# A change to a kernel

A Trainium2 kernel in raw Bass. Each change is traced through the code before it is run; then its result is given, and at the end why.

## The inputs

From the reference program:

~~~python
D_MODEL = 1024
BATCH = 1
SEQ = 256
DEPTH = 1
HEAD_DIM = 64
DSA_GROUPS = ((128, 1), (512, 4), (2048, 16))
DSA_HEADS_PER_GROUP = 4
DSA_HEADS = DSA_HEADS_PER_GROUP * len(DSA_GROUPS)
MOBA_HEADS = 8
MOBA_BLOCK = 256
MOBA_TOPK = 3
MOBA_Q_CHUNK = 64
D_FF = ((8 * D_MODEL // 3 + 127) // 128) * 128
DSA_WIDTH = DSA_HEADS * HEAD_DIM
MOBA_WIDTH = MOBA_HEADS * HEAD_DIM
DSA_OUT = DSA_HEADS_PER_GROUP * HEAD_DIM
IN_WIDTH = 3 * DSA_WIDTH + 3 * MOBA_WIDTH + 2 * D_MODEL
EPS = 1e-6
NEG = -1e30
f32 = jnp.float32
DEPTH_2 = 2
N_Q_A = 16
N_KV_A = 2
GROUP_A = N_Q_A // N_KV_A
WINDOW = 128
BLOCK = 128
N_H_B = 16
ROT_DIM = HEAD_DIM // 4
ROPE_THETA = 500000.0
D_FF_2 = -(-8 * D_MODEL // (3 * 256)) * 256
N_MIXERS = 2
N_A = (DEPTH_2 + 1) // 2
N_B = DEPTH_2 // 2
QKV_A = (N_Q_A + 2 * N_KV_A) * HEAD_DIM
QKV_B = 3 * N_H_B * HEAD_DIM
_drawn_inputs = setup_inputs
def setup_inputs(seed=0):
    out = dict(first_inputs(seed))
    for name, value in second_inputs(seed + 1).items():
        if name != "x":
            out[name + "_2"] = value
    return out
def setup_inputs(seed=0):
    import zlib
    import numpy as np
    out = dict(_drawn_inputs(seed))
    spreads = {}
    factors = {'norm_ffn1': 5.695,
     'norm_mix': 6.612,
     'norm_ffn2': 7.26,
     'norm_final': 2.768,
     'ada_b_2': 3.764,
     'norm1_g_2': 4.204,
     'q_norm_a_2': 8.0,
     'k_norm_a_2': 8.0,
     'sinks_a_2': 32.297,
     'norm2_g_2': 6.08}
    for name, (base, spread) in spreads.items():
        noise = np.random.default_rng([zlib.crc32(name.encode()), seed]).standard_normal(out[name].shape)
        drawn = base * np.exp(spread * noise) if base else spread * noise
        out[name] = __import__('jax').numpy.asarray(drawn.astype(out[name].dtype))
    for name, factor in factors.items():
        out[name] = (out[name] * factor).astype(out[name].dtype)
    return out
~~~

## The kernel

This version passes the check below. Parts that the changes do not touch are left out, as marked.

~~~python
from contextlib import ExitStack
import numpy as np
import concourse.bass as bass
from concourse import mybir
F32 = mybir.dt.float32
F32R = mybir.dt.float32r
I32 = mybir.dt.int32
ALU = mybir.AluOpType
ACT = mybir.ActivationFunctionType
AX = mybir.AxisListType
P = 128
T = 256
D = 1024
C = D // P
# ... lines 15 to 18 left out
RING = 5
EXTRA = 2
AHEAD = 4
UNIT = 2048
HALF = D // 2
# ... lines 24 to 34 left out
BASE, TOTAL = {}, 0
# ... lines 36 to 38 left out
def plan_slots():
# ... lines 40 to 44 left out
    slot, before, count = [], [], []
# ... lines 46 to 65 left out
SLOT, HELD, LOADS = plan_slots()
EXTRA_FIRST = min(u for u in range(BASE["ffn1"], TOTAL) if SLOT[u] >= RING)
H_BASE, _t = {}, 0
for _name, _n in [("norm0", 16), ("norm1", 16), ("y1", 6), ("merged", 8), ("norm2", 16), ("norm4", 16),
                  ("y2", 4), ("norm5", 16), ("norm6", 16), ("y3", 8), ("norm7", 16)]:
    H_BASE[_name] = _t
    _t += _n
X_STAGES = ["ffn0", "w_out", "ffn1", "wo_a", "ffn2", "wo_b", "ffn3"]
X_BASE = {name: 4 * i for i, name in enumerate(X_STAGES)}
# ... lines 75 to 77 left out
ROOT = {(_n, _t): i for i, (_n, _t) in enumerate(
# ... lines 79 to 141 left out
def program(nc, inp, out):
    with ExitStack() as ctx:
        def sb(name, shape, dt=F32):
            return ctx.enter_context(nc.sbuf_tensor(name, shape, dt))
        def sem(name):
            return ctx.enter_context(nc.semaphore(name))
        ring_at = (nc.sbuf_base + 31) // 32 * 32
        raw_main = sb("raw", [P, RING, UNIT])
        lo_main = nc.alloc_sbuf_tensor_at("w_lo", [P, RING, UNIT], F32R, offset=ring_at)
        hi_main = sb("w_hi", [P, RING, UNIT], F32R)
# ... lines 152 to 156 left out
        gate = sb("gate", [P, 2, D])
# ... lines 158 to 161 left out
        cond = sb("cond", [P, C])
# ... lines 163 to 189 left out
        xn = overlay("xn", 56 * T, [P, 2, D])
# ... lines 191 to 207 left out
        raw = [raw_main[:, i, :] for i in range(RING)] + [t[:, :] for t in raw_extra]
        w_lo = [lo_main[:, i, :] for i in range(RING)] + [t[:, :] for t in lo_extra]
        w_hi = [hi_main[:, i, :] for i in range(RING)] + [t[:, :] for t in hi_extra]
        ps = ctx.enter_context(nc.psum_tensor("ps", [P, 8, 512], F32))
# ... lines 212 to 219 left out
        def half(h):
            return slice(h * HALF, (h + 1) * HALF)
        w_loaded = [sem(f"w_loaded{i}") for i in range(RING + EXTRA)]
        first_loaded = [sem(f"first_loaded{i}") for i in range(4)]
        first_hi, first_lo = sem("first_hi"), sem("first_lo")
        ada_loaded = [sem(f"ada_loaded{i}") for i in range(ADA_SLOTS)]
        hi_ready, lo_ready, unit_done = sem("hi_ready"), sem("lo_ready"), sem("unit_done")
        ada_used = sem("ada_used")
        ident_in, const_in, dist_in, mask2_in = sem("ident_in"), sem("const_in"), sem("dist_in"), sem("mask2_in")
        x_loaded, vec_loaded = [sem(f"x_loaded{i}") for i in range(2)], sem("vec_loaded")
        cond_in, sinks_in, pos_in, final_in = sem("cond_in"), sem("sinks_in"), sem("pos_in"), sem("final_in")
        gate_in = [sem(f"gate_in{i}") for i in range(2)]
        cond_ready, zero_set = sem("cond_ready"), sem("zero_set")
        x_new, x_mul, x_final = sem("x_new"), sem("x_mul"), sem("x_final")
        sq_ready, std_ready, rstd_ready, xn_ready = sem("sq_ready"), sem("std_ready"), sem("rstd_ready"), sem("xn_ready")
# ... lines 235 to 241 stand in the diff
        gates_ready, merge_a, merge_b, merge_m = sem("gates_ready"), sem("merge_a"), sem("merge_b"), sem("merge_m")
        rope_v, rope_s, rope_a = sem("rope_v"), sem("rope_s"), sem("rope_a")
        stored = sem("stored")
        A = [{n: sem(f"at_{n}") for n in ("scores", "moved", "max", "nmax", "exp", "rcp", "probs", "turned", "copied",
                                          "pv", "out")}]
        G = {n: sem(f"gq_{n}") for n in ("unit0", "square", "sum", "log", "root", "gained", "spun", "tok", "keyed", "scaled",
                                         "values", "turn", "turned", "scores", "front", "below", "sink", "exp", "flip",
                                         "copied", "pv", "den", "rec", "y", "yturn", "ones")}
        S = {n: sem(f"st_{n}") for n in ("z", "zm", "abs", "e", "ln", "sp", "c", "ex", "a", "pv", "out")}
        block = ctx.enter_context(nc.Block())
        def wait(eng, s, n):
            if n > 0:
                eng.wait_ge(s, n)
        def ffn_gate(f, p):
            return BASE[f"ffn{f}"] + (0 if p == 0 else 3 * p - 1)
# ... lines 257 to 264 stand in the diff
            if f == 0 and (p, t) == (1, 0):
                return 3
            return p if f > 0 and p < 2 else t
        def hid_count(f, p, t):
            first = {(0, 0): 0, (1, 0): 1, (0, 1): 2, (1, 1): 3} if f > 0 else {}
# ... lines 270 to 285 left out
        def _(sp):
            def load(u):
# ... lines 288 to 292 left out
                if u == BASE["ffn2"] + 1:
                    sp.wait_ge(G["turn"], 6)
                    sp.wait_ge(G["sum"], 6)
                elif u == BASE["ffn2"] + 2:
                    sp.wait_ge(G["pv"], 16)
                elif u == EXTRA_FIRST:
                    sp.wait_ge(h_lo, H_BASE["merged"] + 8)
                elif u == BASE["ffn3"] + 1:
                    sp.wait_ge(S["pv"], 8)
                wait(sp, unit_done, HELD[u] + 1)
                sp.dma_start(raw[SLOT[u]], inp["w"][u]).then_inc(w_loaded[SLOT[u]], 16)
            sp.dma_start(const[:, 0:P], inp["const"][:, 0:P]).then_inc(ident_in, 16)
            sp.dma_start(vecs[:, :], inp["vecs"]).then_inc(vec_loaded, 16)
            load(0)
            sp.dma_start(x[:, 1, :], inp["x"].rearrange("(t p) d -> p t d", p=P)[:, 1, :]).then_inc(x_loaded[1], 16)
            for u in range(1, TOTAL):
                if u == BASE["ffn1"] + 8:
                    sp.wait_ge(h_lo, H_BASE["merged"])
                    sp.dma_start(final_g[:, :], inp["final_g"].partition_broadcast(P)).then_inc(final_in, 16)
                    sp.wait_ge(A[0]["moved"], 8)
                    sp.dma_start(const[:, C_DIST:C_DIST + 2 * SEG], inp["masks"]).then_inc(mask2_in, 16)
                if u == BASE["ffn2"] + 8:
                    sp.wait_ge(x_new, X_BASE["wo_a"] + 4)
                    sp.dma_start(gate[:, 0, :], inp["ada_b"][1][2 * D:3 * D].partition_broadcast(P)) \
                        .then_inc(gate_in[0], 16)
                if u == BASE["ffn3"]:
                    sp.wait_ge(x_new, X_BASE["ffn2"] + 4)
# ... lines 320 to 329 stand in the diff
            pool.wait_ge(w_loaded[4], 16)
            for n in range(ADA_UNITS):
                q, k = n // C, n % C
                w = inp[f"ada_w_{q // 6}"].rearrange("(p k) n -> p k n", p=P)
                wait(pool, ada_used, n - ADA_SLOTS + 1)
                pool.dma_start(ada_raw[:, n % ADA_SLOTS, :], w[:, k, (q % 6) * D:(q % 6 + 1) * D]) \
                    .then_inc(ada_loaded[n % ADA_SLOTS], 16)
        @block.scalar
        def _(act):
# ... lines 339 to 341 left out
            act.dma_start(cond[:, :], inp["c"].rearrange("(p k) -> p k", k=C)).then_inc(cond_in, 16)
            def late_inputs():
# ... lines 344 to 348 left out
                for i, q in enumerate(GATE):
                    act.dma_start(gate[:, i, :], inp["ada_b"][0][q * D:(q + 1) * D].partition_broadcast(P)) \
                        .then_inc(gate_in[i], 16)
            def hi(u):
                if u >= TOTAL:
                    return
                act.wait_ge(w_loaded[SLOT[u]], LOADS[u])
                act.activation(w_hi[SLOT[u]], raw[SLOT[u]], ACT.Copy).then_inc(hi_ready, 1)
            tables = []
# ... lines 358 to 364 stand in the diff
                    act.wait_ge(x_final, 2 * t + 2)
                else:
# ... lines 367 to 372 stand in the diff
            def norm_hi(n, t, h):
                for c in range(4 * h, 4 * h + 4):
                    if n in UNSHIFTED:
                        act.wait_ge(tx_done, TX_BASE[n] + 2 * t + h + 1)
                        src = ps[:, 4 + 2 * t + h, (c % 4) * P:(c % 4 + 1) * P]
                        act.activation(h_hi_t[:, c, tok(t)], src, ACT.Copy, scale=vec_t[:, 8 * n + c:8 * n + c + 1]) \
                            .then_inc(h_hi, 1)
                    else:
                        act.wait_ge(h_mod, HM_BASE[n] + C * t + c + 1)
                        act.activation(h_hi_t[:, c, tok(t)], xn[:, t, c * P:(c + 1) * P], ACT.Copy).then_inc(h_hi, 1)
            def ffn(f, n, then):
                late = f < 2
                def silu(p, t):
                    if t == 0:
                        act.wait_ge(gu0_done, f * PAIRS + p + 1)
                    else:
                        act.wait_ge(unit_done, ffn_gate(f, p) + 2)
                    if p == 0 and late:
                        act.wait_ge(rstd_ready, ROOT[2 * f, t] + 1)
                    if p > 0:
                        act.wait_ge(hid_done, hid_count(f, p - 1, t))
                    i = ROOT[2 * f, t] if late else 0
                    act.activation(silu_g[:, t, :], ps[:, gu_bank(f, p, t), 0:T], ACT.Silu,
                                   scale=rstd[:, i:i + 1] if late else 1.0).then_inc(silu_done, 1)
                def hid_hi_of(p, cols, count):
                    act.wait_ge(hidT_done, count)
                    act.activation(hid_hi[:, p % 2, cols], ps[:, 2, cols], ACT.Copy).then_inc(hidhi_done, 1)
                def pair(p):
                    ug, ud = ffn_gate(f, p), ffn_down(f, p - 1)
                    if p > 0:
                        hid_hi_of(p - 1, slice(0, 2 * T), hidT_count(f, p - 1) + 1)
                    hi(ug + AHEAD)
                    silu(p, 0)
                    silu(p, 1)
                    hi(ug + 1 + AHEAD)
                    if p > 0:
# ... lines 409 to 415 stand in the diff
                    silu(0, 0)
                    norm_hi(n, 1, 0)
                    norm_hi(n, 1, 1)
                    hi(u0 + AHEAD)
                    silu(1, 0)
                    hi(u0 + 1 + AHEAD)
                    silu(0, 1)
                    hi(u0 + 2 + AHEAD)
                    hid_hi_of(0, slice(0, 2 * T), hidT_count(f, 0) + 1)
                    silu(1, 1)
                    hi(u0 + 3 + AHEAD)
                    hi(u0 + 4 + AHEAD)
                for p in range(2, PAIRS - 1):
                    pair(p)
# ... lines 430 to 476 left out
            def split_hi(name, src, n, s, count):
                act.wait_ge(s, count)
                for c in range(n):
                    act.activation(h_hi_t[:, y_tile(n, c), :], src(c), ACT.Copy).then_inc(h_hi, 1)
            def copy_out(stage, j, bank, tile, function=ACT.Copy):
                u = BASE[stage] + j
                act.wait_ge(unit_done, u + 1)
# ... lines 484 to 487 left out
            def copy_wide(stage, t, g, tile):
                if t == 0:
                    act.wait_ge(value_done, 2 * (stage == "qkv_b") + g + 1)
                else:
                    act.wait_ge(unit_done, BASE[stage] + 2 * g + 2)
                act.activation(qkv[:, tile:tile + 4, tok(t)], ps[:, 2 * t + g, :].rearrange("p (e n) -> p e n", e=4),
                               ACT.Copy).then_inc(proj_out, 1)
            def copy_values(stage, j, bank, tile):
                u = BASE[stage] + j
                act.wait_ge(unit_done, u + 1)
# ... lines 498 to 501 left out
            def attention(k, jobs):
                a = A[k]
                def exps(j):
                    joint, segs, _ = jobs[j]
# ... lines 506 to 661 left out
            def gqa():
                u0, v0 = BASE["qkv_a"], BASE["wo_a"]
                def squares(e):
# ... lines 665 to 668 left out
                    else:
                        act.wait_ge(unit_done, u0 + last + 1)
                    wait(act, G["sum"], (0, 1, 0, 3, 2, 4)[e])
                    if o is None:
                        act.activation(qk_sq[:, t, 0:2, :], ps[:, 3 * t, 0:P].rearrange("p (h d) -> p h d", h=2),
                                       ACT.Square).then_inc(G["square"], 1)
                        act.activation(v_one[:, t, :, 0:HD], ps[:, 3 * t, P:T].rearrange("p (h d) -> p h d", h=2),
                                       ACT.Copy).then_inc(G["values"], 1)
# ... lines 677 to 694 left out
                def copy_probs(i):
# ... lines 696 to 699 left out
                    act.activation(prob_a[:, i % 3, 0:n, :], ps[:, bank, 0:n * P].rearrange("p (m n) -> p m n", m=n),
                                   ACT.Copy).then_inc(G["copied"], 1)
# ... lines 702 to 714 left out
                def y_hi(k):
                    t, o = k // 2, k % 2
                    act.wait_ge(G["yturn"], k + 1)
                    act.activation(h_hi_t[:, 4 * o:4 * o + 4, tok(t)], ps[:, 0, :].rearrange("p (m n) -> p m n", m=4),
                                   ACT.Copy).then_inc(h_hi, 1)
# ... lines 720 to 784 left out
                norm_root(5, 0)
                copy_probs(15)
                y_hi(3)
                norm_hi(5, 0, 0)
                norm_hi(5, 0, 1)
                hi(v0 + 6)
                hi(v0 + 7)
                norm_root(5, 1)
                load_table(ACT.Silu)
# ... lines 794 to 816 stand in the diff
            copy_wide("w_in", 0, 0, 12)
            hi(BASE["w_in"] + 4)
            copy_wide("w_in", 0, 1, 26)
            copy_wide("w_in", 1, 0, 12)
            hi(BASE["w_in"] + 5)
# ... lines 822 to 825 left out
            for n in range(PASS, 23):
                u = BASE["w_in"] + n
                if n == 22:
                    act.wait_ge(unit_done, u + 1)
# ... lines 830 to 841 left out
            for c in range(C):
                act.wait_ge(merge_m, c // 2 + 1)
                act.activation(h_hi_t[:, c, :], qkv[:, 30 + c, :], ACT.Copy).then_inc(h_hi, 1)
# ... lines 845 to 852 left out
        def _(dve):
            V = nc.vector
            def lo(u):
                if u >= TOTAL:
                    return
                dve.wait_ge(hi_ready, u + 1)
                V.tensor_tensor(w_lo[SLOT[u]], raw[SLOT[u]], w_hi[SLOT[u]].bitcast(F32), ALU.subtract) \
                    .then_inc(lo_ready, 1)
            def ada(n):
# ... lines 862 to 869 left out
                else:
                    dve.wait_ge(ada_used, n)
                    V.scalar_tensor_tensor(acc, ada_raw[:, n % ADA_SLOTS, :], cond[:, k:k + 1], acc, ALU.mult,
                                           ALU.add).then_inc(ada_used, 1)
            def mod_job(q, h):
# ... lines 875 to 883 left out
                part = slice(8 * kind + 4 * h, 8 * kind + 4 * h + 4)
# ... lines 885 to 888 left out
                V.tensor_tensor(mod[:, layer, part], mod[:, layer, part], bias, ALU.add).then_inc(mod_bias, 1)
                if kind in SCALE and h == 1:
                    which = SCALE.index(kind)
                    dve.wait_ge(mod_bias, 8 * layer + 4 * which + 4)
                    V.scalar_tensor_tensor(mod_g[:, layer, which, :], mod[:, layer, 8 * kind:8 * kind + 8], 1.0,
                                           vec_t[:, 32 + 8 * layer + 16 * which:40 + 8 * layer + 16 * which], ALU.add,
                                           ALU.mult).then_inc(modg_done, 1)
            def add_to_x(stage, t, h, factor=None, gated=None):
                last_unit = BASE[stage] + dict(STAGES)[stage] - 1
                if t == 1 and h == 1:
                    dve.wait_ge(unit_done, last_unit + 1)
                else:
                    dve.wait_ge(acc_done, ACC_BASE[stage] + 2 * t + h + 1)
                dst, src = x[:, t, half(h)], ps[:, 4 + 2 * t + h, :]
                if gated is not None:
                    i, count = gated
                    V.tensor_tensor(xn[:, t, half(h)], src, gate[:, i, half(h)], ALU.mult).then_inc(x_mul, 1)
                    dve.wait_ge(x_mul, 4 * count + 2 * t + h + 1)
                    V.tensor_tensor(dst, dst, xn[:, t, half(h)], ALU.add).then_inc(x_new, 1)
                elif factor is not None:
# ... lines 909 to 914 stand in the diff
                V.reciprocal(rstd[:, i:i + 1], std[:, i:i + 1]).then_inc(rstd_ready, 1)
                if n in LATE:
                    return
                dve.wait_ge(rstd_ready, i + 1)
                for h in range(2):
                    if n == 3:
                        if t == 0 and h == 0:
                            dve.wait_ge(final_in, 16)
                        V.scalar_tensor_tensor(x[:, t, half(h)], x[:, t, half(h)], rstd[:, i:i + 1],
                                               final_g[:, half(h)], ALU.mult, ALU.mult).then_inc(x_final, 1)
                    else:
                        V.tensor_scalar(xn[:, t, half(h)], x[:, t, half(h)], rstd[:, i:i + 1], None, ALU.mult) \
# ... lines 927 to 931 left out
            def norm_mul(n, t, h):
                gain, shift = shifted[n]
                dve.wait_ge(tx_done, TX_BASE[n] + 2 * t + h + 1)
                for c in range(4 * h, 4 * h + 4):
                    V.tensor_scalar(xn[:, t, c * P:(c + 1) * P], turned_x(t, h, c), gain[:, c:c + 1], shift[:, c:c + 1],
                                    ALU.mult, ALU.add).then_inc(h_mod, 1)
            def norm_sub(n, t, h):
                for c in range(4 * h, 4 * h + 4):
                    dve.wait_ge(h_hi, h_count(n, t, c))
                    V.tensor_tensor(h_lo_t[:, c, tok(t)], xn[:, t, c * P:(c + 1) * P],
                                    h_hi_t[:, c, tok(t)].bitcast(F32), ALU.subtract).then_inc(h_lo, 1)
            def norm_lo(n, t, h):
                if n not in UNSHIFTED:
                    norm_mul(n, t, h)
                    norm_sub(n, t, h)
                    return
                dve.wait_ge(h_hi, h_count(n, t, 4 * h + 3))
                for c in range(4 * h, 4 * h + 4):
                    V.scalar_tensor_tensor(h_lo_t[:, c, tok(t)], turned_x(t, h, c), vec_t[:, 8 * n + c:8 * n + c + 1],
                                           h_hi_t[:, c, tok(t)].bitcast(F32), ALU.mult, ALU.subtract) \
                        .then_inc(h_lo, 1)
            def ffn(f, n, then, factor=None, gated=None):
                late = f < 2
                def hidden(p, t):
                    i = ROOT[2 * f, t] if late else 0
                    if t == 0:
                        dve.wait_ge(gu0_done, f * PAIRS + p + 1)
                    else:
                        dve.wait_ge(unit_done, ffn_gate(f, p) + 2)
                    dve.wait_ge(silu_done, hid_count(f, p, t))
                    if p > 1:
                        dve.wait_ge(hidT_done, hidT_count(f, p - 2) + 1)
                    up = ps[:, gu_bank(f, p, t), T:2 * T]
                    if late:
                        V.scalar_tensor_tensor(hid[:, p % 2, t, :], up, rstd[:, i:i + 1], silu_g[:, t, :],
                                               ALU.mult, ALU.mult).then_inc(hid_done, 1)
                    else:
                        V.tensor_tensor(hid[:, p % 2, t, :], silu_g[:, t, :], up, ALU.mult).then_inc(hid_done, 1)
                def hid_lo_of(p, cols, count):
                    dve.wait_ge(hidhi_done, count)
                    V.tensor_tensor(hid_lo[:, p % 2, cols], ps[:, 2, cols], hid_hi[:, p % 2, cols].bitcast(F32),
                                    ALU.subtract).then_inc(hidlo_done, 1)
# ... lines 974 to 976 left out
                def pair(p):
                    ug, ud = ffn_gate(f, p), ffn_down(f, p - 1)
                    units = ada_of_pair(f * PAIRS + p)
                    if p > 0:
                        hid_lo_of(p - 1, slice(0, 2 * T), hidT_count(f, p - 1) + 1)
                    lo(ug + AHEAD)
                    hidden(p, 0)
                    hidden(p, 1)
                    for k in units[0:2]:
                        ada(k)
                    lo(ug + 1 + AHEAD)
                    for k in units[2:3]:
                        ada(k)
                    if p > 0:
                        lo(ud + AHEAD)
                    for k in units[3:4]:
                        ada(k)
# ... lines 994 to 1003 stand in the diff
                    norm_lo(n, 1, 0)
                    norm_lo(n, 1, 1)
                    lo(u0 + AHEAD)
                    hidden(1, 0)
                    lo(u0 + 1 + AHEAD)
                    hidden(0, 1)
                    lo(u0 + 2 + AHEAD)
                    hid_lo_of(0, slice(0, 2 * T), hidT_count(f, 0) + 1)
                    hidden(1, 1)
                    lo(u0 + 3 + AHEAD)
                    lo(u0 + 4 + AHEAD)
                for p in range(2, PAIRS - 1):
                    pair(p)
# ... lines 1017 to 1072 left out
            def split_lo(name, src, n, tiles=None):
                for c in range(n) if tiles is None else tiles:
                    dve.wait_ge(h_hi, H_BASE[name] + c + 1)
# ... lines 1076 to 1078 left out
            def attention(k, jobs):
                a = A[k]
                def front(j):
                    joint, segs, _ = jobs[j]
# ... lines 1083 to 1101 left out
                    V.tensor_scalar(stat[:, b, 4:8], stat[:, b, 0:4], -0.125, None, ALU.mult).then_inc(a["nmax"], 1)
                def back(j):
                    joint, segs, _ = jobs[j]
# ... lines 1105 to 1109 left out
                    if joint:
                        V.tensor_scalar(soft[:, b, 0:n, 0:P], soft[:, b, 0:n, 0:P], stat[:, b, 0:1], None, ALU.mult)
                        V.tensor_scalar(soft[:, b, 0:n, P:SEG], soft[:, b, 0:n, P:SEG], stat[:, b, 2:3], None,
                                        ALU.mult).then_inc(a["probs"], 1)
# ... lines 1114 to 1120 left out
            def merge():
                def gated(b, first, bank, s):
# ... lines 1123 to 1125 left out
                def parts(b):
                    for c in (2 * b, 2 * b + 1):
                        dve.wait_ge(h_hi, H_BASE["merged"] + c + 1)
                        V.tensor_tensor(h_lo_t[:, c, :], qkv[:, 30 + c, :], h_hi_t[:, c, :].bitcast(F32),
                                        ALU.subtract).then_inc(h_lo, 1)
                dve.wait_ge(gates_ready, 1)
                dve.wait_ge(proj_out, 23)
                dve.wait_ge(unit_done, BASE["w_up"] + 1)
# ... lines 1134 to 1137 left out
                for b in range(4):
                    if b < 3:
                        dve.wait_ge(up_done, b + 1)
                    else:
                        dve.wait_ge(unit_done, BASE["w_up"] + 3)
# ... lines 1143 to 1145 left out
                    V.tensor_tensor(qkv[:, 30 + 2 * b:32 + 2 * b, :], qkv[:, 30 + 2 * b:32 + 2 * b, :],
                                    qkv[:, 38 + 2 * b:40 + 2 * b, :], ALU.add).then_inc(merge_m, 1)
# ... lines 1148 to 1151 left out
            def angles():
# ... lines 1153 to 1159 left out
                count = [0]
# ... lines 1161 to 1177 left out
                half = 3.1415925
# ... lines 1179 to 1340 left out
            def stick():
# ... lines 1342 to 1349 left out
                def softplus(j):
                    dve.wait_ge(S["ln"], j + 1)
                    V.scalar_tensor_tensor(sp_buf[:, j % 2], z_bufs[j % 4][:, :, :], 0.0, sp_buf[:, j % 2],
                                           ALU.max, ALU.add).then_inc(S["sp"], 1)
                def exponent(j):
                    dve.wait_ge(S["c"], j + 1)
                    z = z_bufs[j % 4][:, :, :]
                    V.tensor_tensor(z, z, ps[:, 2:4, 0:SEG], ALU.subtract).then_inc(S["ex"], 1)
                def y_lo(j):
                    dve.wait_ge(h_hi, H_BASE["y3"] + j + 1)
# ... lines 1360 to 1407 left out
                add_to_x("wo_b", 0, 0, None, (0, 2))
                add_to_x("wo_b", 0, 1, None, (0, 2))
# ... lines 1410 to 1414 left out
                norm_sub(7, 0, 0)
                norm_sub(7, 0, 1)
                add_to_x("wo_b", 1, 0, None, (0, 2))
                add_to_x("wo_b", 1, 1, None, (0, 2))
                norm_rstd(7, 1)
# ... lines 1420 to 1442 stand in the diff
            dve.wait_ge(dist_in, 16)
            front, back = attention(0, attention_jobs_1())
            for n in range(23):
                t = n - DSA_FIRST
                if 1 <= t <= 8:
# ... lines 1448 to 1464 left out
        def _(pe):
# ... lines 1466 to 1471 left out
            def three_wide(dst, x_hi, x_lo, slot, cols, start, last):
                wh, wl = w_hi[slot][:, cols], w_lo[slot][:, cols]
                TE.matmul(dst, x_hi, wh, start=start, stop=False, skip_group_check=True)
                TE.matmul(dst, x_lo, wh, start=False, stop=False, skip_group_check=True)
                return TE.matmul(dst, x_hi, wl, start=False, stop=last, skip_group_check=True)
            def pair_unit(u, bank, parts=(0, 1)):
                for part in parts:
                    if part == 0:
                        pe.wait_ge(lo_ready, u + 1)
# ... lines 1481 to 1484 left out
                    if part == 1:
                        i.then_inc(unit_done, 1)
            def rows_unit(u, bank, x_hi, x_lo, first, last):
                pe.wait_ge(lo_ready, u + 1)
# ... lines 1489 to 1493 left out
                i.then_inc(unit_done, 1)
            def turn_x(n, t):
                if n == 0:
                    pe.wait_ge(x_loaded[t], 16)
                elif n in LATE:
                    pe.wait_ge(x_new, X_BASE[X_BEFORE_NORM[n]] + 2 * t + 2)
                src = x if n in LATE else xn
                for c in range(C):
                    if n not in LATE and c % 4 == 0:
                        pe.wait_ge(xn_ready, XN_BASE[n] + 2 * t + c // 4 + 1)
                    m = TE.transpose(ps[:, 4 + 2 * t + c // 4, (c % 4) * P:(c % 4 + 1) * P],
                                     src[:, t, c * P:(c + 1) * P], ident)
                    if c % 4 == 3:
                        m.then_inc(tx_done, 1)
# ... lines 1508 to 1514 left out
            def value_unit(u, t, bank):
                if t == 0:
                    pe.wait_ge(lo_ready, u + 1)
# ... lines 1518 to 1520 left out
                if t == 1:
                    i.then_inc(unit_done, 1)
            def value_pass(stage, n):
                for t in range(2):
                    for g in range(2):
                        for part in range(2):
                            u = BASE[stage] + 2 * g + part
                            if (t, g, part) == (0, 1, 0):
                                turn_x(n, 1)
                            if t == 0:
                                pe.wait_ge(lo_ready, u + 1)
                            for c in range(4 * part, 4 * part + 4):
                                if g == 0:
                                    pe.wait_ge(h_lo, h_count(n, t, c))
                                i = three_wide(ps[:, 2 * t + g, :], h_hi_t[:, c, tok(t)], h_lo_t[:, c, tok(t)], SLOT[u],
                                               slice((c % 4) * HALF, (c % 4 + 1) * HALF), c == 0, c == C - 1)
                            if t == 1:
                                i.then_inc(unit_done, 1)
                            elif part == 1:
# ... lines 1540 to 1557 stand in the diff
                        i.then_inc(unit_done, 1)
                    elif part == 1:
                        i.then_inc(gu0_done, 1)
                def turn_hid(p, tiles):
                    if p == PAIRS - 1 or p == 0:
# ... lines 1563 to 1569 left out
                def hi_of(p):
                    return lambda k, t: hid_hi[:, p % 2, t * T + k * P:t * T + (k + 1) * P]
                def lo_of(p):
                    return lambda k, t: hid_lo[:, p % 2, t * T + k * P:t * T + (k + 1) * P]
                def down(p, t, h, last=False):
                    return wide_rows([ffn_down(f, p)], t, h, hi_of(p), lo_of(p), [0], p == 0, last)
                def down_all(p):
                    pe.wait_ge(hidlo_done, hidT_count(f, p) + 1)
                    pe.wait_ge(lo_ready, ffn_down(f, p) + 1)
# ... lines 1579 to 1581 left out
                    i.then_inc(unit_done, 1)
                def mod_job(p):
# ... lines 1584 to 1586 left out
                    pe.wait_ge(ada_used, C * (q + 1))
                    wait(pe, mod_read, 2 * q + h)
                    if q % 6 in GATE:
                        TE.matmul(ps[:, 3, :], ones, ada_acc[:, q % 2, half(h)], start=True, stop=True) \
                            .then_inc(mod_ps, 1)
                        return
                    for k in range(4):
                        m = TE.transpose(ps[:, 3, k * P:(k + 1) * P],
# ... lines 1595 to 1601 stand in the diff
                    for t in range(2):
                        gate_up(1, 0, t)
                    turn_hid(0, (0, 1))
                    for t in range(2):
                        gate_up(1, 1, t)
                else:
                    gate_up(0, 0, 0)
                    gate_up(0, 1, 0)
                    turn_x(n, 1)
                    gate_up(1, 0, 0)
                    gate_up(1, 1, 0)
                    gate_up(0, 0, 1)
                    gate_up(0, 1, 1)
# ... lines 1615 to 1631 left out
                pe.wait_ge(lo_ready, ffn_down(f, p) + 1)
                down(p - 1, 0, 0)
                turn_hid(p, (0,))
                down(p - 1, 0, 1)
                pe.wait_ge(hidlo_done, hidT_count(f, p) + 1)
                for h in range(2):
                    down(p, 0, h, True).then_inc(acc_done, 1)
                gate_up(p, 0, 1)
                gate_up(p, 1, 1)
                if then is not None and then != 4:
                    turn_x(then, 0)
                down(p - 1, 1, 0)
                turn_hid(p, (1,))
                down(p - 1, 1, 1).then_inc(unit_done, 1)
                if then == 4:
# ... lines 1647 to 1653 stand in the diff
                l_of = lambda k, t: h_lo_t[:, k, tok(t)]
                def rows(t, j, h):
                    if h == 0:
                        pe.wait_ge(lo_ready, u0 + j + 1)
                        if name == "y2":
                            pe.wait_ge(h_lo, H_BASE[name] + 2 * t + j // 2 + 1)
                        else:
                            pe.wait_ge(h_lo, H_BASE[name] + 2 * j + 2)
                    i = wide_rows([u0 + j], t, h, h_of, l_of, [2 * j], j == 0, j == 3)
                    if j == 3 and (t, h) != (1, 1):
                        i.then_inc(acc_done, 1)
                    elif t == 1 and h == 1:
                        i.then_inc(unit_done, 1)
# ... lines 1667 to 1679 left out
            def attention(k, jobs):
# ... lines 1681 to 1699 left out
                def pv(j):
                    joint, segs, _ = jobs[j]
# ... lines 1702 to 1719 left out
            def gqa():
                u0 = BASE["qkv_a"]
                wo, _ = rows_parts("wo_a", "y2", 5)
                def unit(j, t, half):
                    u = u0 + j
                    if t == 0 and half == 0:
                        pe.wait_ge(lo_ready, u + 1)
# ... lines 1727 to 1737 left out
                    if half == 1:
                        i.then_inc(unit_done if t == 1 else G["unit0"], 1)
                def turn_qk(e):
                    t, o = PREPS[e]
                    wait(pe, G["turned"], e)
                    if e == 5:
                        pe.wait_ge(h_lo, H_BASE["y2"] + 1)
# ... lines 1745 to 1891 left out
            def stick():
# ... lines 1893 to 1902 left out
                def c(j):
                    pe.wait_ge(S["sp"], j + 1)
# ... lines 1905 to 1920 left out
                wo, _ = rows_parts("wo_b", "y3", 7)
# ... lines 1922 to 1970 left out
                    for h in range(2):
                        wo(1, j, h)
                turn_x(7, 0)
                for j in (2, 3):
                    for h in range(2):
# ... lines 1976 to 1984 stand in the diff
            step = attention(0, attention_jobs_1())
            for n in range(PASS, 23):
                before = max(m for m in range(n) if W_IN_BANKS[m] == W_IN_BANKS[n])
                pe.wait_ge(proj_out, before + 1)
                if n == 22:
# ... lines 1990 to 1997 left out
            for j in range(3):
                u = BASE["w_up"] + j
                first = (0, 2, 4)[j]
                pe.wait_ge(h_lo, H_BASE["y1"] + first + 2)
# ... lines 2002 to 2007 left out
                pe.wait_ge(lo_ready, u + 1)
                for b in range(4):
# ... lines 2010 to 2014 left out
                    i.then_inc(up_done if b < 3 else unit_done, 1)
# ... lines 2016 to 2021 left out
def kernel(**inputs):
# ... lines 2023 to 2033 left out
    def gate_up(gate, up, i):
        two = np.stack([arr(gate, i).reshape(2, 4, P, PAIRS, T), arr(up, i).reshape(2, 4, P, PAIRS, T)], 4)
        return two.transpose(3, 0, 2, 1, 4, 5).reshape(PAIRS, 2, P, UNIT)
    def ffn(gate, up, down, i):
# ... lines 2038 to 2071 left out
~~~

## The check

Each version is built for the chip and then run in the instruction-level simulator with its race detector on. The run must end, and the outputs must be finite and agree with the reference within bounds. A version can fail by a data race, a semaphore race, a deadlock, NaN or inf, wrong values, a read of memory that it has not written, or a refusal by the build. The simulator fills memory that was never written with NaN and refuses most reads of bytes that still belong to an earlier tile.

## Change 1, to the kernel above

~~~diff
--- before.py
+++ after.py
@@ -235,7 +235,7 @@
         tx_done, h_hi, h_lo, h_mod = sem("tx_done"), sem("h_hi"), sem("h_lo"), sem("h_mod")
         gu0_done, silu_done, hid_done = sem("gu0_done"), sem("silu_done"), sem("hid_done")
         hidT_done, hidhi_done, hidlo_done = sem("hidT_done"), sem("hidhi_done"), sem("hidlo_done")
-        acc_done = sem("acc_done")
+        acc_done, last_done = sem("acc_done"), sem("last_done")
         proj_out = sem("proj_out")
         mod_ps, mod_read, mod_bias, modg_done = sem("mod_ps"), sem("mod_read"), sem("mod_bias"), sem("modg_done")
         up_done, value_done = sem("up_done"), sem("value_done")
@@ -257,8 +257,7 @@
         def ffn_down(f, p):
             return BASE[f"ffn{f}"] + min(3 * p + 4, FFN_UNITS - 1)
         def h_count(n, t, c):
-            order = ((0, 0), (1, 0), (0, 1), (1, 1)) if n == 0 else ((0, 0), (0, 1), (1, 0), (1, 1))
-            return H_BASE[f"norm{n}"] + 4 * order.index((t, c // 4)) + c % 4 + 1
+            return H_BASE[f"norm{n}"] + C * t + c + 1
         def hidT_count(f, p):
             return (PAIRS + 1) * f + p
         def gu_bank(f, p, t):
@@ -320,10 +319,12 @@
                     sp.dma_start(gate[:, 1, :], inp["ada_b"][1][5 * D:6 * D].partition_broadcast(P)) \
                         .then_inc(gate_in[1], 16)
                 load(u)
-            for t in range(2):
-                sp.wait_ge(x_new, X_BASE["ffn3"] + 2 * t + 2)
-                sp.dma_start(out[t * P:(t + 1) * P, :], x[:, t, :]).then_inc(stored, 16)
-            sp.wait_ge(stored, 32)
+            sp.wait_ge(x_new, X_BASE["ffn3"] + 2)
+            sp.dma_start(out[0:P, :], x[:, 0, :]).then_inc(stored, 16)
+            for n, cols in ((3, half(0)), (4, slice(HALF, HALF + T)), (5, slice(HALF + T, D))):
+                sp.wait_ge(x_new, X_BASE["ffn3"] + n)
+                sp.dma_start(out[P:T, cols], x[:, 1, cols]).then_inc(stored, 16)
+            sp.wait_ge(stored, 64)
         @block.gpsimd
         def _(pool):
             pool.memset(table[:, 0:1], 0.0).then_inc(zero_set, 1)
@@ -358,7 +359,7 @@
             def load_table(function):
                 tables.append(function)
                 act.activation(table[:, len(tables):len(tables) + 1], table[:, 0:1], function)
-            def norm_root(n, t):
+            def norm_square(n, t):
                 if n == 0:
                     act.wait_ge(x_loaded[t], 16)
                 elif n == 4:
@@ -367,6 +368,10 @@
                     act.wait_ge(x_new, X_BASE[X_BEFORE_NORM[n]] + 2 * t + 2)
                 i = ROOT[n, t]
                 act.activation(junk[:, :], x[:, t, :], ACT.Square, accum_out=ssq[:, i:i + 1]).then_inc(sq_ready, 1)
+            def norm_root(n, t, squared=False):
+                if not squared:
+                    norm_square(n, t)
+                i = ROOT[n, t]
                 act.wait_ge(sq_ready, i + 1)
                 act.activation(std[:, i:i + 1], ssq[:, i:i + 1], ACT.Sqrt, bias=eps, scale=1.0 / D) \
                     .then_inc(std_ready, 1)
@@ -409,7 +414,13 @@
                         hi(ud + AHEAD)
                 u0 = BASE[f"ffn{f}"]
                 if f == 0:
-                    pair(0)
+                    silu(0, 0)
+                    silu(0, 1)
+                    hi(3)
+                    act.wait_ge(cond_in, 16)
+                    act.activation(cond[:, :], cond[:, :], ACT.Silu).then_inc(cond_ready, 1)
+                    hi(4)
+                    hi(5)
                     pair(1)
                     late_inputs()
                 else:
@@ -794,23 +805,25 @@
             act.wait_ge(zero_set, 1)
             load_table(ACT.Sqrt)
             act.wait_ge(vec_loaded, 16)
+            norm_square(0, 0)
             norm_hi(0, 0, 0)
             for c in range(4):
                 act.wait_ge(first_loaded[c], 16)
                 act.activation(w_hi[0][:, c * 512:(c + 1) * 512], raw[0][:, c * 512:(c + 1) * 512], ACT.Copy) \
                     .then_inc(first_hi if c < 3 else hi_ready, 1)
+            norm_hi(0, 0, 1)
             norm_hi(0, 1, 0)
-            norm_hi(0, 0, 1)
-            hi(1)
+            act.wait_ge(w_loaded[SLOT[1]], LOADS[1])
+            for c in range(4):
+                act.activation(w_hi[1][:, c * 512:(c + 1) * 512], raw[1][:, c * 512:(c + 1) * 512], ACT.Copy) \
+                    .then_inc(first_hi if c < 3 else hi_ready, 1)
             norm_hi(0, 1, 1)
             hi(2)
+            norm_square(0, 1)
             act.wait_ge(const_in, 16)
-            norm_root(0, 0)
-            norm_root(0, 1)
+            norm_root(0, 0, True)
+            norm_root(0, 1, True)
             load_table(ACT.Silu)
-            hi(3)
-            act.wait_ge(cond_in, 16)
-            act.activation(cond[:, :], cond[:, :], ACT.Silu).then_inc(cond_ready, 1)
             ffn(0, 0, 1)
             norm_hi(1, 1, 0)
             norm_hi(1, 1, 1)
@@ -909,6 +922,17 @@
                     V.scalar_tensor_tensor(dst, src, factor, dst, ALU.mult, ALU.add).then_inc(x_new, 1)
                 else:
                     V.tensor_tensor(dst, dst, src, ALU.add).then_inc(x_new, 1)
+            def add_last(i, count):
+                for q in range(2):
+                    if q == 0:
+                        dve.wait_ge(last_done, 1)
+                    else:
+                        dve.wait_ge(unit_done, TOTAL)
+                    cols = slice(HALF + q * T, HALF + (q + 1) * T)
+                    V.tensor_tensor(xn[:, 1, cols], ps[:, 7, q * T:(q + 1) * T], gate[:, i, cols], ALU.mult) \
+                        .then_inc(x_mul, 1)
+                    dve.wait_ge(x_mul, 4 * count + 4 + q)
+                    V.tensor_tensor(x[:, 1, cols], x[:, 1, cols], xn[:, 1, cols], ALU.add).then_inc(x_new, 1)
             def norm_rstd(n, t):
                 i = ROOT[n, t]
                 dve.wait_ge(std_ready, i + 1)
@@ -994,10 +1018,18 @@
                     modulation(p)
                 def add(t):
                     for h in range(2):
-                        add_to_x(f"ffn{f}", t, h, factor, gated)
+                        if f == 3 and t == 1 and h == 1:
+                            add_last(*gated)
+                        else:
+                            add_to_x(f"ffn{f}", t, h, factor, gated)
                 u0 = BASE[f"ffn{f}"]
                 if f == 0:
-                    pair(0)
+                    hidden(0, 0)
+                    hidden(0, 1)
+                    lo(3)
+                    dve.wait_ge(cond_ready, 1)
+                    lo(4)
+                    lo(5)
                     pair(1)
                 else:
                     hidden(0, 0)
@@ -1420,23 +1452,23 @@
                 lo(v0 + 7)
             dve.wait_ge(vec_loaded, 16)
             norm_lo(0, 0, 0)
-            for c in range(4):
-                if c < 3:
-                    dve.wait_ge(first_hi, c + 1)
-                else:
-                    dve.wait_ge(hi_ready, 1)
-                cols = slice(c * 512, (c + 1) * 512)
-                V.tensor_tensor(w_lo[0][:, cols], raw[0][:, cols], w_hi[0][:, cols].bitcast(F32), ALU.subtract) \
-                    .then_inc(first_lo if c < 3 else lo_ready, 1)
+            def first_units(u):
+                for c in range(4):
+                    if c < 3:
+                        dve.wait_ge(first_hi, 3 * u + c + 1)
+                    else:
+                        dve.wait_ge(hi_ready, u + 1)
+                    cols = slice(c * 512, (c + 1) * 512)
+                    V.tensor_tensor(w_lo[u][:, cols], raw[u][:, cols], w_hi[u][:, cols].bitcast(F32), ALU.subtract) \
+                        .then_inc(first_lo if c < 3 else lo_ready, 1)
+            first_units(0)
+            norm_lo(0, 0, 1)
             norm_lo(0, 1, 0)
-            norm_lo(0, 0, 1)
-            lo(1)
+            first_units(1)
             norm_lo(0, 1, 1)
             lo(2)
             norm_rstd(0, 0)
             norm_rstd(0, 1)
-            lo(3)
-            dve.wait_ge(cond_ready, 1)
             ffn(0, 0, 1, factor=0.5)
             norm_lo(1, 1, 0)
             norm_lo(1, 1, 1)
@@ -1540,18 +1572,18 @@
                                 i.then_inc(value_done, 1)
             def ffn(f, n, then):
                 u0 = BASE[f"ffn{f}"]
-                def gate_up(p, part, t):
+                def gate_up(p, part, t, chunks=(0, 1, 2, 3)):
                     u = ffn_gate(f, p) + part
-                    if t == 0 and u > 0:
+                    if t == 0 and u > 1:
                         pe.wait_ge(lo_ready, u + 1)
                     before = bank_before(f, p, t)
                     if part == 0 and before is not None:
                         pe.wait_ge(hid_done, hid_count(f, *before))
-                    for c in range(4 * part, 4 * part + 4):
+                    for c in (4 * part + k for k in chunks):
                         if p == 0:
                             pe.wait_ge(h_lo, h_count(n, t, c))
-                        if u == 0 and t == 0:
-                            pe.wait_ge(*((first_lo, c + 1) if c < 3 else (lo_ready, 1)))
+                        if u < 2 and t == 0:
+                            pe.wait_ge(*((first_lo, 3 * u + c % 4 + 1) if c % 4 < 3 else (lo_ready, u + 1)))
                         i = three_wide(ps[:, gu_bank(f, p, t), :], h_hi_t[:, c, tok(t)], h_lo_t[:, c, tok(t)], SLOT[u],
                                        slice((c % 4) * 512, (c % 4 + 1) * 512), c == 0, c == C - 1)
                     if t == 1:
@@ -1595,7 +1627,9 @@
                                          ada_acc[:, q % 2, h * HALF + k * P:h * HALF + (k + 1) * P], ident)
                     m.then_inc(mod_ps, 1)
                 if f == 0:
-                    gate_up(0, 0, 0)
+                    gate_up(0, 0, 0, (0, 1, 2))
+                    turn_x(0, 1)
+                    gate_up(0, 0, 0, (3,))
                     gate_up(0, 0, 1)
                     gate_up(0, 1, 0)
                     gate_up(0, 1, 1)
@@ -1647,7 +1681,15 @@
                     turn_x(then, 0)
                 pe.wait_ge(hidlo_done, hidT_count(f, p) + 2)
                 down(p, 1, 0, True).then_inc(acc_done, 1)
-                down(p, 1, 1, True).then_inc(unit_done, 1)
+                if f < 3:
+                    down(p, 1, 1, True).then_inc(unit_done, 1)
+                    return
+                for q in range(2):
+                    for k in range(2):
+                        i = three_wide(ps[:, 7, q * T:(q + 1) * T], hi_of(p)(k, 1), lo_of(p)(k, 1),
+                                       SLOT[ffn_down(f, p)], slice(k * D + HALF + q * T, k * D + HALF + (q + 1) * T),
+                                       False, k == 1)
+                    i.then_inc(last_done if q == 0 else unit_done, 1)
             def rows_parts(stage, name, then):
                 u0 = BASE[stage]
                 h_of = lambda k, t: h_hi_t[:, k, tok(t)]
@@ -1976,9 +2018,8 @@
                         wo(1, j, h)
             pe.wait_ge(ident_in, 16)
             turn_x(0, 0)
-            for _ in range(10):
+            for _ in range(6):
                 TE.matmul(ps[:, 0, 0:P], ident, ident, start=True, stop=True)
-            turn_x(0, 1)
             ffn(0, 0, 1)
             pe.wait_ge(const_in, 16)
             value_pass("w_in", 1)
~~~

### Trace

1. Hunks in order.
 - Semaphores: adds `last_done`.
 - `h_count`: norm 0 now uses the order t0h0, t0h1, t1h0, t1h1 (`C*t+c+1`).
 - SP tail: three stores for t=1 (columns 0:512, 512:768, 768:1024), waits `x_new` base+2..5, `stored` 64.
 - ACT: `norm_square` split from `norm_root` (`junk`, `ssq`, `sq_ready`).
 - ACT ffn0: pair 0 unrolled, with `hi(3)`, the cond Silu, `hi(4)` and `hi(5)`.
 - ACT head: reordered, with unit 1 split in four (`first_hi` to 6).
 - DVE: `add_last` on PSUM bank 7, `xn`, `x`, `gate`, `x_mul`, `x_new`.
 - DVE ffn: the last add goes to `add_last`; ffn0 pair 0 unrolled without its `ada` and `modulation` calls.
 - DVE head: `first_units(0/1)` (`first_lo` to 6), reordered `norm_lo`.
 - PE `gate_up`: `chunks` argument and per-chunk waits for u=0,1.
 - PE ffn0: `turn_x(0, 1)` placed between chunks 2 and 3.
 - PE tail, f=3: the last down product is cut into two 256-column pieces of bank 7.
 - PE head: 6 warm-up matmuls instead of 10, `turn_x(0, 1)` moved.

2. `h_count` for norm 0: (0,0)→1..4, (0,1)→5..8, (1,0)→9..12, (1,1)→13..16. ACT calls `norm_hi` in exactly that order and DVE calls `norm_lo` likewise. Counts for `h_hi` and `h_lo` agree. The other norms already used this order.

3. Can the head form a cycle?
 - PE: `turn_x(0,0)` gives `tx_done` 1, 2. It then takes chunks 0..2, needing `h_lo` 1..3 and `first_lo` 1..3.
 - ACT: square, `norm_hi(0,0,0)` on `tx_done` 1, then unit 0 in four pieces, giving `first_hi` 3 and `hi_ready` 1.
 - DVE: `norm_lo(0,0,0)` on `h_hi` 4, then `first_units(0)` gives `first_lo` 3 and `lo_ready` 1.
 - PE then passes and runs `turn_x(0,1)`, giving `tx_done` 3, 4. ACT's `norm_hi(0,1,0)`, waiting for 3, runs.
 - ACT's unit 1 raises `first_hi` to 4..6 and `hi_ready` to 2. DVE waits `3*u+c+1` = 4, 5, 6 and then 2. PE waits `first_lo` 4, 5, 6, then `lo_ready` 2.
 No cycle here. The slot index `w_lo[u]` for u=1 assumes `SLOT[1] == 1`; `plan_slots` is left out.

4. Split `gate_up(0,0,0)`: `start` is `c == 0`, so only the first call opens the group in bank 0. `turn_x(0,1)` writes banks 6 and 7, so its flags do not clear bank 0. The `(3,)` call has part 0, t 0 and increments nothing. `gate_up(0,0,1)` gives `unit_done` 1, and `gate_up(0,1,0)` gives `gu0_done` 1. Closed.

5. Are the two `junk` writes ordered, since the `sq_ready` wait between them is gone? ACT's second square comes after its wait on `tx_done` 3. PE reached that after `h_lo` 3, which DVE gave after `h_hi` 4, an ACT increment issued after the first square. The Trainium skill's page on TensorE gives ACT a strict FIFO. The chain orders the two writes. `norm_root(0,0,True)` waits `sq_ready` 1 and `norm_root(0,1,True)` waits 2, before each reads its `ssq` column. Whether `junk` overlays another buffer is in omitted lines.

6. Unrolled pair 0. ACT: `silu(0,0)`, `silu(0,1)`, then `hi(3)`, `hi(4)`, `hi(5)`. DVE: `hidden` twice, then `lo(3)`, `lo(4)`, `lo(5)`. The next pair takes 6, 7, 8. PE needs `lo_ready` 4 only for `gate_up(1,1,t)`, after `turn_hid(0)`, which needs only `hid_done`. `hi(5)` reuses no slot, so its load waits for no `unit_done`. No cycle.
 The removed `pair(0)` also called `ada(k)` for `ada_of_pair(0)` and `modulation(0)`. If that list held units, `ada_used` would fall short and later waits would hang. `ada_of_pair` is left out. The new `cond_ready` wait stands before `pair(1)`, which fits any unit there. This stays open.

7. Tail counts. The ffn3 gated adds give `x_mul` up to 4*count+3 before `add_last`. Its own increments are 4*count+4 and 4*count+5, and the waits are `4 * count + 4 + q`. `x_new` reaches base+3 after (1,0), then base+4 and base+5. SP waits 3, 4, 5 for columns 0:512, 512:768, 768:1024. Four stores give 64. All consistent.

8. Tail values. For f=3, q=0 multiplies k=0, 1 into `ps[:, 7, 0:256]` with unit columns k*1024+512..767. q=1 takes k*1024+768..1023 into columns 256:512. `start` is False for both, so they add to the partial sum already in bank 7. The sum is the same as the one wide product's, if `wide_rows` (left out) uses the same layout.

9. Who touches bank 7 at the same time? PE issues q=0: six matmuls, the last with `.then_inc(last_done)`. With no wait, it then issues six matmuls of q=1, writing `ps[:, 7, 256:512]` on all 128 partitions, the last raising `unit_done` to TOTAL.
 DVE for q=0 runs `dve.wait_ge(last_done, 1)` and then `V.tensor_tensor(xn[:, 1, cols], ps[:, 7, q * T:(q + 1) * T], gate..., ALU.mult)`, reading bank 7 columns 0:256 on the same partitions. It does not wait for `unit_done` TOTAL until q=1.

10. Does anything hold PE's q=1 writes back until that read ends? The `three_wide` calls contain only `TE.matmul`, and the loop has no `pe.wait_ge`. Does anything hold the read back until q=1 ends? Only `last_done`, raised before q=1. So the read and the writes are unordered. The columns are disjoint, so the values would be correct by address. But the Trainium skill's PSUM page states that a TensorE write and a VectorE read in one bank × 32-partition quadrant at once raise `PSUM_COLLISION`, even at disjoint columns, with wrong data for the reader. Both accesses cover all four quadrants of bank 7.

11. Is the overlap likely in time? The six q=1 matmuls of 256 columns each follow immediately on the queue, while DVE starts as soon as `last_done` lands. DVE's preceding work, `add_to_x` for (1,0), waits on `acc_done` raised before q=0. It may still be running when `last_done` lands, which could narrow the window, but no semaphore closes it. The old form waited for `last_unit + 1` before reading bank 7. Unlike it, `norm_lo` waits for `h_hi` of `4*h+3` before reading any column of its bank, and `hidden` waits for `silu_done`: bank-wide order is kept elsewhere.

12. Weighing. The head reordering traces clean apart from the omitted `ada_of_pair` and `SLOT`, whose failure would be a hang but is not shown. The printed fault is in the tail: the bank 7 read after `last_done` against PE's q=1 writes to bank 7, with no wait either way. It is a PSUM bank conflict. The forecast is that the race detector reports it.

Verdict before the run: it fails with a data race (chance of passing: 13 in 100).

### Result

The version failed with a data race.

~~~text
PsumBankConflict: PSUM bank conflict (core 0): DVE READ(ps) and the earlier PE WRITE(ps) both use PSUM bank 7, partitions 0-31, and nothing orders them: the earlier instruction is PE instruction #6020 and engine DVE is only synchronized with PE instructions through #6014.
Prior Instruction I-11247 :  PE Matmult out=[dt.float32@ps_set+3840:[[4096, 128], [1, 256]]] in=[dt.float32r@w_lo_49_set+3840:[[10240, 128], [1, 256]], dt.float32r@hid_hi_60_set+384:[[1024, 128], [1, 128]]] start_tensor_calc=False stop_tensor_calc=True tile_size=(128, 128) tile_position=(0, 0)  update:S[unit_done]++1
Current Instruction I-4351 : DVE TensorTensor wait:S[last_done]>=1 out=[dt.float32@xn_70_set+1536:[[2048, 128], [1, 256]]] in=[dt.float32@ps_set+3584:[[4096, 128], [1, 256]], dt.float32@gate_set+1536:[[2048, 128], [1, 256]]] op=AluOpType.mult  update:S[x_mul]++1
~~~

## Trying a fix

Steps 9 and 10 found it: DVE I-4351 waits `last_done` >= 1, PE #6014, while I-11247, #6020, ends q=1 in bank 7. With both pieces in bank 7, a repair must order read and writes; waiting on PE for `x_new` after q=0 keeps the early quarter, unlike a later DVE wait.

~~~diff
--- before.py
+++ after.py
@@ -1686,4 +1686,6 @@
                     return
                 for q in range(2):
+                    if q == 1:
+                        pe.wait_ge(x_new, X_BASE["ffn3"] + 4)
                     for k in range(2):
                         i = three_wide(ps[:, 7, q * T:(q + 1) * T], hi_of(p)(k, 1), lo_of(p)(k, 1),
~~~

The fourth ffn3 `x_new` increment follows the q=0 multiply through `x_mul`, so PE writes q=1 only after bank 7 was read, and DVE reads q=1 after `unit_done` TOTAL. The q=0 add needs from PE only increments raised before q=1, such as `last_done` and earlier `acc_done`, so no cycle arises. Three adds precede it, which makes the count 4. The remaining risk is wrong values: the piece columns rest on the left-out `wide_rows` layout. Chance of passing: 88 in 100.

The patched version passed the check.

The run confirms that the message is gone, the run ends and the outputs stay within bounds; the patched version was not run on a chip. The patch cures the conflict in both directions. It gives up the overlap of the q=1 matmuls with the q=0 multiply and add. That is more order than needed: PE waits for the add as well, though only the multiply reads bank 7, so by the printed lines waiting on `x_mul` there would suffice; that form was not run.

## Why change 1 failed

The deciding rule comes from the Trainium skill's PSUM page and the message: accesses of two engines to one bank × 32-partition quadrant must be ordered, whatever the columns. Before the change, one wide product raised `unit_done` after its last write, and `add_to_x` waited for `last_unit + 1` before its read.

A chip would be harmed where the two overlap in time: the page gives `PSUM_COLLISION`, status 1004 and mostly wrong data for the reader. Not run on a chip.

The trace in hindsight. The forecast before the change's run was right; steps 9 and 10 decided it.

Step 11 overstates one contrast: "`norm_lo` waits for `h_hi` of `4*h+3`" holds only for norms in `UNSHIFTED`. The others go through `norm_mul`, which waits on `tx_done`, raised after the bank's fourth transpose. Bank-wide order still holds there.

Step 12 names a hang as the failure of both `ada_of_pair` and `SLOT`. For `SLOT` that is false: if `SLOT[1]` were not 1, the semaphore counts would be the same, but `w_hi[1]`, `raw[1]` and `w_lo[1]` would be the wrong slot, which shows as wrong values, a race or a read of unwritten memory.

Steps 3, 5, 6 and 8 leaned on left-out lines: `plan_slots`, the placing of `junk`, `ada_of_pair` and `wide_rows`. The patched version keeps the reordered head and the split product, and it passed, so their doubts are settled for this check.

To carry over. When a PSUM result is split so that a reader may start on one part while TensorE still writes the rest, check that the parts lie in different banks or different 32-partition quadrants, or that a wait orders the read and the later writes. Disjoint columns of one bank still conflict where the accesses share a quadrant.
